# A change to a kernel

A Trainium2 kernel in raw Bass for eight cores. Each change is traced through the code before it is run; then its result is given, and at the end why.

## The inputs

From the reference program:

~~~python
D_MODEL = 2048
BATCH = 4
SEQ = 4096
DEPTH = 1
HEAD_DIM = 128
D_ATTN = D_MODEL // 2
N_ATTN_HEADS = D_ATTN // HEAD_DIM
D_GMLP = D_MODEL - D_ATTN
N_GMLP_HEADS = D_GMLP // HEAD_DIM
D_MIX = D_ATTN + D_GMLP
CHUNK = 128
Q_BLOCK = 128
D_FF = 4 * D_MODEL
EPS = 1e-6
def setup_inputs(seed: int = 0) -> dict:
    key = jax.random.key(seed)
    ks = jax.random.split(key, 20)
    L = DEPTH
    nrm = jax.random.normal
    x = nrm(ks[0], (BATCH, SEQ, D_MODEL), jnp.float32)
    norm_mix_g = 1.0 + 0.02 * nrm(ks[1], (L, D_MODEL), jnp.float32)
    w_qkv = nrm(ks[2], (L, D_MODEL, 3 * D_ATTN), jnp.float32) * D_MODEL ** -0.5
    w_f = nrm(ks[3], (L, D_MODEL, N_ATTN_HEADS), jnp.float32) * 0.1 * D_MODEL ** -0.5
    w_g = nrm(ks[4], (L, D_MODEL, 2 * D_GMLP), jnp.float32) * D_MODEL ** -0.5
    w_in = jnp.concatenate([w_qkv, w_f, w_g], axis=-1)
    b_f = jax.random.uniform(ks[5], (L, N_ATTN_HEADS), jnp.float32, 1.0, 5.0)
    gmlp_ln_g = 1.0 + 0.02 * nrm(ks[6], (L, D_GMLP), jnp.float32)
    gmlp_ln_b = 0.02 * nrm(ks[7], (L, D_GMLP), jnp.float32)
    w_s = nrm(ks[8], (L, N_GMLP_HEADS, CHUNK, CHUNK), jnp.float32) * CHUNK ** -0.5
    b_s = 1.0 + 0.1 * nrm(ks[9], (L, N_GMLP_HEADS, CHUNK), jnp.float32)
    attn_out_g = 1.0 + 0.02 * nrm(ks[10], (L, D_ATTN), jnp.float32)
    gmlp_out_g = 1.0 + 0.02 * nrm(ks[11], (L, D_GMLP), jnp.float32)
    w_out = nrm(ks[12], (L, D_MIX, D_MODEL), jnp.float32) * D_MIX ** -0.5
    norm_ffn_g = 1.0 + 0.02 * nrm(ks[13], (L, D_MODEL), jnp.float32)
    w_ff1 = nrm(ks[14], (L, D_MODEL, D_FF), jnp.float32) * D_MODEL ** -0.5
    w_ff2 = nrm(ks[15], (L, D_FF, D_MODEL), jnp.float32) * D_FF ** -0.5
    norm_final_g = 1.0 + 0.02 * nrm(ks[16], (D_MODEL,), jnp.float32)
    return {"x": x, "norm_mix_g": norm_mix_g, "w_in": w_in, "b_f": b_f,
            "gmlp_ln_g": gmlp_ln_g, "gmlp_ln_b": gmlp_ln_b, "w_s": w_s, "b_s": b_s,
            "attn_out_g": attn_out_g, "gmlp_out_g": gmlp_out_g, "w_out": w_out,
            "norm_ffn_g": norm_ffn_g, "w_ff1": w_ff1, "w_ff2": w_ff2,
            "norm_final_g": norm_final_g}
~~~

## The kernel

This version passes the check below. Parts that the changes do not touch are left out, as marked.

~~~python
import contextlib
import itertools
import numpy as np
import concourse.bass as bass
import concourse.mybir as mybir
from concourse.bass_utils import run_bass_kernel_spmd
F32 = mybir.dt.float32
BF16 = mybir.dt.bfloat16
U8 = mybir.dt.uint8
I32 = mybir.dt.int32
AF = mybir.ActivationFunctionType
ALU = mybir.AluOpType
# ... lines 13 to 15 left out
DM = 2048
NH = 8
DFF = 8192
NCH = 4
KC = DM // 128
DA = NH * 128
EC = 2 * NH
NOWN = NCH * 512
NTOT = 2 * NOWN
DIN = 5 * DA + NH
NT = 2 * NCH
NBLK = NTOT // 128
NDG = DM // 512
NFG = DFF // 2048
# ... lines 30 to 39 left out
        self.off = 0
        self.n = 0
    def alloc(self, name, shape, dtype):
        nb = (4 if dtype == F32 else 2) * int(np.prod(shape[1:]))
        off = (self.off + 31) // 32 * 32
        assert off + nb <= self.size, "SBUF arena overflow at %s: %d + %d > %d" % (name, off, nb, self.size)
        self.n += 1
        t = self.nc.alloc_sbuf_tensor_at("%s_%d" % (name, self.n), list(shape), dtype, offset=self.base + off)
        self.off = off + nb
        return t
class Chain:
    def __init__(self, e, sem):
        self.e, self.sem, self.n = e, sem, 0
    def did(self, ins):
        ins.then_inc(self.sem, 1)
        self.n += 1
    def settle(self):
        self.e.wait_ge(self.sem, self.n)
def build():
# ... lines 59 to 85 left out
    MTs = dscr("MTs", [EC, 128, NOWN])
# ... lines 87 to 98 left out
    for fg in range(NFG):
# ... lines 100 to 105 left out
    for fg in range(NFG):
# ... lines 107 to 113 left out
    def then_piece(name, by, upto, slot=None):
# ... lines 115 to 118 left out
        ring_order.append((name, slot, n_slot[slot], by, upto))
# ... lines 120 to 128 left out
    for tt in range(NCH):
        pieces_in_turn(["ff1_0_%d" % fq for fq in range(4)], "f1")
        for fg in range(NFG):
            if fg + 1 < NFG:
                pieces_in_turn(["ff1_%d_%d" % (fg + 1, fq) for fq in range(4)], "f1")
            if fg == NFG - 1 and tt + 1 < NCH:
                pieces_in_turn(out_names, "op")
            if fg == NFG - 1 and tt == NCH - 1:
# ... lines 137 to 145 left out
    def h2_banks(tt):
        return (0, 1) if tt == 0 else (4, 5)
    op_order = [by_block(tt == 0) for tt in range(NCH)]
    f2_order = [[by_block(tt == NCH - 1 and fg == NFG - 1) for fg in range(NFG)] for tt in range(NCH)]
    A = Arena(nc, 207 * 1024)
    ident_f = A.alloc("ident_f", [128, 128], F32)
    ident_b = A.alloc("ident_b", [128, 128], BF16)
# ... lines 153 to 157 left out
    g1col = A.alloc("g1col", [128, KC], F32)
    g2col = A.alloc("g2col", [128, KC], F32)
# ... lines 160 to 166 left out
    RR = A.alloc("RR", [128, 2, NOWN // 128], F32)
    RR0 = A.alloc("RR0", [128, 2, NOWN // 128], F32)
    rsA = A.alloc("rsA", [128, 32], F32)
# ... lines 170 to 175 stand in the diff
    hT = [A.alloc("hT%d" % i, [128, KC, 512], BF16) for i in range(4)]
    vst_off = A.off
    vst = A.alloc("vst", [128, NH, 4, 128], BF16)
# ... lines 179 to 185 stand in the diff
    A.off = ut_off
    xin_first = [A.alloc("xin_first%d" % i, [128, DM], F32) for i in range(2)]
    A.off = ut_end
    wsT = A.alloc("wsT", [128, NH, 128], BF16)
# ... lines 190 to 197 left out
    A.off = x_off
# ... lines 199 to 205 left out
    t1 = [A.alloc("t1_%d" % i, [128, 4, 128], F32) for i in range(2)]
    sqb = A.alloc("sqb", [128, 2, NH, 128], BF16)
    sq_end = A.off
    A.off = g_off
# ... lines 210 to 219 left out
    FH = A.alloc("FH", [128, 3, NH, NBLK // 2], BF16)
    NTB, NP = 3, 6
    g_end = A.off
    A.off = g_end
# ... lines 224 to 226 left out
    A.off = vst_off
    KT0 = [A.alloc("KT0_%d" % i, [128, 2, 512], BF16) for i in range(2)]
    V0 = [A.alloc("V0_%d" % i, [128, 2, 4, 128], BF16) for i in range(2)]
    A.off = ut_off + NH * 512 * 2
    Tb0 = [A.alloc("Tb0_%d" % i, [128, 512], F32) for i in range(NTB)]
    Lc0 = A.alloc("Lc0", [128, 512], F32)
    A.off = gv_off
    acc0 = [A.alloc("acc0_%d" % i, [128, 512], F32) for i in range(2)]
    an0 = [A.alloc("an0_%d" % i, [128, 512], F32) for i in range(2)]
    A.off = x_off
# ... lines 237 to 240 left out
    A.off = mark
# ... lines 242 to 249 left out
    A.off = hT_off
# ... lines 251 to 253 left out
    h2T = A.alloc("h2T", [128, KC, 512], BF16)
    A.off = h_off
# ... lines 256 to 264 left out
    A.off = gf_off
# ... lines 266 to 272 left out
    A.off = max(A.off, sq_end)
    rj_off = A.off
    junk2 = A.alloc("junk2", [128, DM], BF16)
    A.off = rj_off
    rtmp = [A.alloc("rtmp%d" % i, [128, 512], F32) for i in range(2)]
    st8 = A.alloc("st8", [128, 16], F32)
    A.off = at0_off
    xnb2 = [A.alloc("xnb2_%d" % i, [128, DM], BF16) for i in range(4)]
    A.off = at0_off
    ost_last = [A.alloc("ost_last%d" % i, [128, DM], F32) for i in range(2)]
    A.off = at1_off
    ost = [A.alloc("ost%d" % i, [128, DM], F32) for i in range(2)]
    A.off = at1_off
    wring.append(A.alloc("wring3", [128, 16, 512], BF16))
    A.off = x1_0_off
    wring.append(A.alloc("wring4", [128, 16, 512], BF16))
    KTu, Vu = [], []
    for i, off in enumerate((x1_0_off, x1_1_off)):
        A.off = off
# ... lines 292 to 303 left out
    ps = [nc.alloc_psum_tensor("ps%d" % i, [128, 512], F32) for i in range(8)]
    def psb(i):
        return ps[i][:].bitcast(BF16)
    PS_T, PS_R, PS_F = (0, 1), (2, 3, 4, 5), 6
# ... lines 308 to 317 left out
    for oi in range(NT):
# ... lines 319 to 323 left out
    for pi, t in q_order:
# ... lines 325 to 330 left out
        for pi in range(NPG):
# ... lines 332 to 343 left out
    PS_S, PS_O = ((0, 1), (2, 3)), ((6, 7), (4, 5))
# ... lines 345 to 381 left out
    for qi in range(NCH):
        banks = PS_S[min(qi, 1)]
        for k in range(n_steps(qi)):
            g = item_at(qi, k)
            if g is not None:
                s_no["S", g] = len(s_by)
                s_bank.append(banks[len(s_by) % len(banks)])
                s_by.append(("S", g + 1))
            u = unit_ending(qi, k - LAG)
            if u is not None:
                s_no["L", u] = len(s_by)
                s_bank.append(banks[len(s_by) % len(banks)])
                s_by.append(("L", u + 1))
    M_ALL = 2 * (NFG - 1) * 16 + 16
# ... lines 396 to 411 left out
    for tt in range(NCH - 1):
# ... lines 413 to 415 left out
    with contextlib.ExitStack() as es:
        def sem(name):
            return es.enter_context(nc.semaphore(name))
        s_cast = {name: sem("cast_" + name) for name in cast_order}
        s_const, s_gconst = sem("consts"), sem("gmlp_consts")
        s_w = {name: sem("w_" + name) for name in list(w_slot) + ["f"]}
        s_ring = [sem("ring%d" % i) for i in range(5)]
        s_x = [sem("xin%d" % i) for i in range(4)]
# ... lines 424 to 430 stand in the diff
        s_x1 = [sem("x1_%d" % i) for i in range(2)]
        s_out = [sem("out%d" % i) for i in range(2)]
        s_pool0, s_cst = sem("pool_consts"), sem("dve_consts")
        s_mm, s_f, s_tr = sem("group_done"), sem("f_done"), sem("transposed")
        s_mix, s_ssq = sem("mixed"), sem("ssq_done")
        s_evD, s_evA, s_fe, s_hT = sem("emptied_dve"), sem("emptied_act"), sem("f_emptied"), sem("hT_ready")
        s_sq, s_xn, s_dv = sem("x_squared"), sem("x_normed"), sem("dve_chain")
        s_vln, s_t1, s_gm, s_sqb, s_mw, s_ssqe = sem("vln"), sem("t1"), sem("gm"), sem("gm_squared"), sem("mst_written"), sem("ssq_emptied")
        s_lfe, s_lfl, s_cum, s_FH = sem("gate_exp"), sem("gate_log"), sem("gate_cum"), sem("FH_ready")
        s_ft, s_fsb = sem("F_transposed"), sem("F_copied")
        s_S, s_T, s_P, s_M, s_PV = sem("S"), sem("T"), sem("P"), sem("P_masked"), sem("PV")
        s_acc, s_sums, s_lnl = sem("P_added"), sem("sums"), sem("ln_sums")
        s_lc, s_an, s_pl, s_SQ, s_astw, s_ssqa = sem("Lc"), sem("an"), sem("pool_chain"), sem("SQ"), sem("ast"), sem("ssqa")
        s_RR = sem("RR")
        s_op, s_ope = sem("outproj"), sem("outproj_added")
# ... lines 446 to 451 stand in the diff
        N_SSQ = NCH * 4
        def projections_over(e):
# ... lines 454 to 458 left out
            e.wait_ge(s_mw, 2 * N_SSQ)
            e.wait_ge(s_ssqe, 2)
# ... lines 461 to 467 stand in the diff
                tt, b = ORDER[n // 4], n % 4
                src, r0 = (x_own, tt * 512) if tt < NCH else (x_ext, (tt - NCH) * 512)
                if n >= 6:
                    e.wait_ge(s_xn, n - 1)
                elif n >= 4:
# ... lines 473 to 476 left out
            for dst, src in ((par[:, 0:1], par_d[:]), (g1col[:], g1col_d[:]), (g2col[:], g2col_d[:]), (gacol[:], gacol_d[:]),
                             (ggcol[:], ggcol_d[:]), (bfb[:], bf_d[0:1, :].partition_broadcast(128)), (wsTf[:], wsT_d[:])):
                e.dma_start(out=dst, in_=src).then_inc(s_const, 16)
            for n in range(4, 4 * NT):
# ... lines 481 to 483 left out
            def fill_ring(upto):
                while ring[0] < min(upto, len(ring_order)):
                    name, slot, n, by, until = ring_order[ring[0]]
                    e.wait_ge(s_cast[name], 16)
                    if slot in last:
                        e.wait_ge(s_done[last[slot][0]], last[slot][1])
                    elif slot == 4:
                        e.wait_ge(s_fo, 4 * (NCH - 1))
                    else:
                        e.wait_ge(s_mm, use_done(*under[slot]))
                    e.dma_start(out=wring[slot][:], in_=pieces[name][0][:]).then_inc(s_ring[slot], 16)
                    last[slot] = (by, until)
                    ring[0] += 1
# ... lines 497 to 506 left out
                e.dma_start(out=values(u)[:, :, 0:4 * (qi + 1), :], in_=Vs[h].rearrange("p (x s) d -> p x s d", x=2)[:, :, 0:4 * (qi + 1), :]).then_inc(s_uv[i], 16)
            def load_merged(tt):
# ... lines 509 to 518 stand in the diff
                e.dma_start(out=x1b[tt % 2][:], in_=x_own[tt * 512:(tt + 1) * 512, :].rearrange("(b p) d -> p b d", p=128)).then_inc(s_x1[tt % 2], 16)
            def load_gfin(tt):
                n = tile_items[tt + 1][0] + tile_items[tt + 1][1]
# ... lines 522 to 527 left out
            e.wait_ge(s_xn, 4 * NT)
            e.wait_ge(s_tr, 8 * NT)
            e.wait_ge(s_vst, 16 * NT)
            for i in range(NPG):
                e.wait_ge(s_kst[i], 16 * (NT + 1))
# ... lines 533 to 544 left out
            fill_ring(2)
            load_merged(0)
            fill_ring(4)
# ... lines 548 to 550 left out
            pos = 4
            for tt in range(NCH):
                nxt = tt + 1 < NCH
                m0, m1 = m_range(tt)
                fill_ring(pos + 2)
                for m in range(M_ALL):
                    if nxt and tt >= 1 and m == m0 - 4:
                        load_unit(NH * (tt + 1))
                        load_unit(NH * (tt + 1) + 1)
                    if m % 4 == 3:
                        fill_ring(pos + m // 4 + 3)
                    for u in units_through[tt, m] if nxt else ():
                        if (u + 2) // NH == tt + 1:
                            load_unit(u + 2)
                    if nxt and m == m1 + 1:
                        load_x1(tt + 1)
                        load_gfin(tt)
                    if nxt and m == m1 + 4:
# ... lines 569 to 575 stand in the diff
            for i in range(2):
                e.wait_ge(s_out[i], 16 * (2 * NCH))
        @block.tensor
        def _(e):
# ... lines 580 to 588 left out
            def x_transpose(oi, b, half):
                n = 8 * oi + 2 * b + half
                e.wait_ge(s_xn, 4 * oi + b + 1)
                if n >= 2:
                    e.wait_ge(s_hT, n - 1)
                for c in range(8):
                    k = half * 8 + c
                    ins = e.transpose(out=psb(PS_T[half])[:, c * 128:(c + 1) * 128], in_=xnb[b][:, k * 128:(k + 1) * 128], identity=ident_b[:])
                ins.then_inc(s_tr, 1)
            def by_feature(kind, t, pi, j, hTt, i=None):
                n = use_no[kind, t, pi, j]
                name = "%s%d" % (kind, pi)
                e.wait_ge(s_w[name], 16)
                bank_free(n)
                for c in range(KC):
                    ins = e.matmul(ps[PS_R[n % 4]][:], lhsT=W[w_slot[name]][:, c, j * 128:(j + 1) * 128], rhs=hTt[:, c, :], start=(c == 0), stop=(c == KC - 1))
                    if c == KC - 1:
                        ins.then_inc(s_mm, 1)
# ... lines 607 to 609 left out
            def by_token(kind, t, pi, b, hTt):
                n = use_no[kind, t, pi, b]
                name = "%s%d" % (kind, pi)
                e.wait_ge(s_w[name], 16)
                bank_free(n)
                for c in range(KC):
                    ins = e.matmul(ps[PS_R[n % 4]][:], lhsT=hTt[:, c, b * 128:(b + 1) * 128], rhs=W[w_slot[name]][:, c, :], start=(c == 0), stop=(c == KC - 1))
                ins.then_inc(s_mm, 1)
            def mix(g):
                e.wait_ge(s_vln, g + 1)
                for hh in range(2):
                    bank = 7 if hh == 0 else PS_F
                    if g >= 1:
                        e.wait_ge(s_t1, 2 * (g - 1) + hh + 1)
                    else:
                        e.wait_ge(s_an, NH)
                    for j in range(4):
                        h = hh * 4 + j
                        ins = e.matmul(ps[bank][:, j * 128:(j + 1) * 128], lhsT=vln[g % 2][:, h * 128:(h + 1) * 128], rhs=wsT[:, h, :], start=True, stop=True)
                    ins.then_inc(s_mix, 1)
            def gm_squares(g):
# ... lines 631 to 633 left out
                for h in range(NH):
                    ins = e.matmul(ps[sq_bank(g)][:, g:g + 1], lhsT=sqb[:, g % 2, h, :], rhs=ones_b[:, 0:1], start=(h == 0), stop=(h == NH - 1))
                ins.then_inc(s_ssq, 1)
# ... lines 637 to 679 left out
            def attn_squares(qi):
                e.wait_ge(s_SQ, qi + 1)
                for b in range(4):
                    ins = e.matmul(ps[PS_S[min(qi, 1)][0]][:, b:b + 1], lhsT=SQ[min(qi, 1)][:, b * 128:(b + 1) * 128], rhs=ones_f[:, 0:1], start=True, stop=True)
                ins.then_inc(s_ssqa, 1)
# ... lines 685 to 687 left out
            for oi in range(NT):
                hTt = hT[oi % 4]
                e.wait_ge(s_hT, 8 * (oi + 1))
# ... lines 691 to 698 left out
                else:
                    e.wait_ge(s_fe, oi)
                for b in range(4):
                    for c in range(KC):
                        ins = e.matmul(ps[PS_F][:, b * NH:(b + 1) * NH], lhsT=hTt[:, c, b * 128:(b + 1) * 128], rhs=Wf[:, c, :],
                                       start=(c == 0), stop=(c == KC - 1))
                ins.then_inc(s_f, 1)
            for i, ((pi, t), j) in enumerate(itertools.product(q_order, range(4))):
                if i == 8:
                    e.wait_ge(s_fsb, 1)
                by_feature("q", t, pi, j, hT[t], i)
                if i == 3:
                    e.wait_ge(s_lfl, 1)
                    e.wait_ge(s_hT, 8 * NT)
                    e.matmul(ps[0][:, 0:NBLK * NH], lhsT=tri_f[:], rhs=LF[:].rearrange("p s h -> p (s h)"), start=True, stop=True).then_inc(s_cum, 1)
                    e.matmul(ps[1][:, 0:NBLK * NH], lhsT=ones_f[:], rhs=LF[:].rearrange("p s h -> p (s h)"), start=True, stop=True).then_inc(s_cum, 1)
                if i == 6:
                    e.wait_ge(s_FH, 1)
                    for x in range(3):
                        ins = e.matmul(ps[1][:, 256:384], lhsT=FH[:, x].rearrange("p h b -> p (h b)"), rhs=ident_b[:], start=(x == 0), stop=(x == 2))
                    ins.then_inc(s_ft, 1)
            for i in range(8):
                by_feature("u", 0, i // 4, i % 4, hT[0])
                if i == 4:
                    attn_squares(0)
            for g in range(N_SSQ):
                t, b = g // 4, g % 4
                for pi in range(NPG):
                    by_token("z", t, pi, b, hT[t])
                if t + 1 < NCH:
                    for i in (2 * b, 2 * b + 1):
                        by_feature("u", t + 1, i // 4, i % 4, hT[t + 1])
# ... lines 731 to 734 left out
            def outproj(tt):
# ... lines 736 to 742 left out
                for i, (dg, b) in enumerate(op_order[tt]):
# ... lines 744 to 751 left out
                    for c in range(NH):
                        ins = e.matmul(ps[pg][:], lhsT=mT[:, NH + c, b * 128:(b + 1) * 128], rhs=slot[dg][:, NH + c, 0:512], start=(c == 0), stop=(c == NH - 1))
                    ins.then_inc(s_op, 1)
                    if tt == 0 and i == 1:
                        mix(N_SSQ - 1)
                        gm_squares(N_SSQ - 2)
# ... lines 758 to 775 stand in the diff
                    for k in steps_at(tt, m, c // 5 - 1):
                        attn_step(tt + 1, k)
                if c == 15 and tt + 1 < NCH and m == M_ALL - 4:
                    attn_squares(tt + 1)
            def ff1(tt, fg, m0):
                if fg == 0:
                    e.wait_ge(s_h2T, 8 * (tt + 1))
                    e.wait_ge(s_ope, 16 * (tt + 1))
                for fq in range(4):
                    slot = piece()
                    for j in range(4):
                        n = (tt * NFG + fg) * 16 + fq * 4 + j
                        if n >= 2:
                            e.wait_ge(s_relu, n - 1)
                        for c in range(KC):
                            ins = e.matmul(ps[n % 2][:], lhsT=slot[:, c, j * 128:(j + 1) * 128], rhs=h2T[:, c, :], start=(c == 0), stop=(c == KC - 1))
                            if c == KC - 1:
                                ins.then_inc(s_f1, 1)
                            beside(tt, m0 + fq * 4 + j, c)
            def ff2(tt, fg, m0):
                e.wait_ge(s_aT, (tt * NFG + fg + 1) * 16)
                slot = {}
                for i, (dg, b) in enumerate(f2_order[tt][fg]):
                    n = (tt * NFG + fg) * 16 + i
# ... lines 800 to 802 left out
                        e.wait_ge(s_f2e, n - 1)
                    for c in range(16):
                        ins = e.matmul(ps[6 + n % 2][:], lhsT=aT[fg % 2][:, c, b * 128:(b + 1) * 128], rhs=slot[dg][:, c, 0:512], start=(c == 0), stop=(c == 15))
# ... lines 806 to 818 stand in the diff
                    if fg + 1 < NFG:
                        ff1(tt, fg + 1, 16 + 32 * fg)
                    if fg == NFG - 1 and tt + 1 < NCH:
# ... lines 822 to 824 left out
        def _(e):
            def x_square(oi, b):
                n = 4 * oi + b
                e.wait_ge(s_x_of[n], 16 * xin_load[n])
                if n >= 1:
                    e.wait_ge(s_sq, n)
                e.activation(out=junk[:], in_=xin_at[n][:], func=AF.Square, accum_out=st4[:, b:b + 1]).then_inc(s_sq, 1)
            n_kst = [0]
            def store_kst(dst, tile, pi):
# ... lines 834 to 836 left out
                e.dma_start(out=dst[pi * 4:(pi + 1) * 4, :, tile * 512:(tile + 1) * 512].rearrange("h p t -> p h t"), in_=kst[n % 2][:]).then_inc(s_kst[n % 2], 16)
            def from_bank(kind, t, pi, b, out, func):
                n = use_no[kind, t, pi, b]
# ... lines 840 to 842 left out
            def gm_square(g):
                if g >= 2:
                    e.wait_ge(s_ssq, g - 1)
                for hh in range(2):
                    e.wait_ge(s_gm, 2 * g + hh + 1)
                    e.activation(out=sqb[:, g % 2, hh * 4:(hh + 1) * 4, :], in_=t1[hh][:], func=AF.Square).then_inc(s_sqb, 1)
# ... lines 849 to 875 left out
            def unit_store(u):
                qi, h = u // NH, u % NH
                e.wait_ge(s_astw, u + 1)
# ... lines 879 to 890 stand in the diff
                else:
                    e.wait_ge(s_cst, 7)
# ... lines 893 to 900 stand in the diff
            e.activation(out=fe[:], in_=fe[:], func=AF.Ln, bias=1.0).then_inc(s_lfe, 1)
            for i in range(4 * len(q_order)):
                for j in range(3):
# ... lines 904 to 909 left out
            def u_gelu(t, i):
                if t == 1 and i == 0:
                    e.wait_ge(s_an, NH)
                if t >= 2 and i == 0:
                    e.wait_ge(s_gm, 8 * (t - 1))
# ... lines 915 to 921 stand in the diff
            e.wait_ge(s_astw, NH)
            e.wait_ge(s_sums, NH)
            for g in range(N_SSQ):
# ... lines 925 to 927 left out
                for pi in range(NPG):
                    from_bank("z", t, pi, b, gv[g % 2][:, pi * 512:(pi + 1) * 512], GELU)
# ... lines 930 to 953 left out
            def relu(tt, fg, m0):
# ... lines 955 to 958 left out
                for i in range(16):
                    if tt >= 1 and fg == 0 and 1 <= i <= 4:
                        out_store(tt - 1, i - 1)
                    n = (tt * NFG + fg) * 16 + i
# ... lines 963 to 969 left out
            def final_square(tt, b):
                e.wait_ge(s_f2e, 64 * tt + 48 + f2_order[tt][NFG - 1].index((NDG - 1, b)) + 1)
                if b >= 1:
                    e.wait_ge(s_fs, 4 * tt + b)
                elif tt + 1 < NCH:
# ... lines 975 to 983 left out
            for tt in range(NCH):
                for fg in range(NFG):
# ... lines 986 to 997 left out
        def _(e):
            own = Chain(e, s_dv)
            def rsqrt(dst, src, n, last):
# ... lines 1001 to 1003 left out
                own.did(e.tensor_scalar(out=dst.bitcast(I32), in0=ta.bitcast(I32), scalar1=-1.0, scalar2=float(0x5f3759df), op0=ALU.mult, op1=ALU.add))
                own.settle()
                for i in range(3):
                    own.did(e.tensor_tensor(out=tb, in0=dst, in1=dst, op=ALU.mult))
                    own.settle()
                    own.did(e.tensor_tensor(out=tb, in0=tb, in1=src, op=ALU.mult))
                    own.settle()
                    own.did(e.tensor_scalar(out=tb, in0=tb, scalar1=-0.5, scalar2=1.5, op0=ALU.mult, op1=ALU.add))
                    own.settle()
                    ins = e.tensor_tensor(out=dst, in0=dst, in1=tb, op=ALU.mult)
                    if i == 2 and last is not None:
                        ins.then_inc(last, 1)
                    else:
                        own.did(ins)
                        own.settle()
            def x_norm(oi, b):
                n = 4 * oi + b
                e.wait_ge(s_sq, n + 1)
                own.did(e.tensor_scalar(out=st4[:, b:b + 1], in0=st4[:, b:b + 1], scalar1=1.0 / DM, scalar2=EPS, op0=ALU.mult, op1=ALU.add))
                own.settle()
                rsqrt(st4[:, 4 + b:5 + b], st4[:, b:b + 1], 1, None)
# ... lines 1025 to 1037 stand in the diff
                n_kst[0] += 1
                if k >= 2 and j == 0:
                    e.wait_ge(s_kst[k % 2], 16 * (k // 2))
                n = use_no[kind, t, pi, j]
                e.wait_ge(s_mm, n + 1)
                e.tensor_copy(out=kst[k % 2][:, j, :], in_=ps[PS_R[n % 4]][:]).then_inc(s_evD, 1)
            def attn_step(qi, k):
                g = item_at(qi, k)
                if g is not None:
# ... lines 1047 to 1053 left out
                    e.scalar_tensor_tensor(out=Tb[late(u)][g % NTB][:, 0:N], in0=ps[s_bank[s_no["S", g]]][:, 0:N], scalar=SCALE, in1=Fqb[late(u)][u % 2][:, c0:c0 + N],
                                           op0=ALU.mult, op1=ALU.add).then_inc(s_T, 1)
# ... lines 1056 to 1061 left out
                if u is not None:
# ... lines 1063 to 1066 left out
                    e.tensor_tensor(out=an[late(u)][u % 2][:], in0=ps[PS_O[late(u)][u % 2]][:], in1=Lc[late(u)][:], op=ALU.mult).then_inc(s_an, 1)
            def attn_scale(qi):
                e.wait_ge(s_ssqa, qi + 1)
                src = RR0[:, 0, qi * 4:(qi + 1) * 4]
                own.did(e.tensor_scalar(out=src, in0=ps[PS_S[min(qi, 1)][0]][:, 0:4], scalar1=1.0 / DA, scalar2=EPS, op0=ALU.mult, op1=ALU.add))
# ... lines 1072 to 1074 left out
            e.tensor_copy(out=ident_b[:], in_=ident_f[:]).then_inc(s_cst, 1)
            e.tensor_copy(out=ones_b[:], in_=ones_f[:]).then_inc(s_cst, 1)
            e.tensor_scalar(out=tri_b[:], in0=tri_f[:], scalar1=3.0e38, scalar2=None, op0=ALU.mult).then_inc(s_cst, 1)
            e.memset(SSQ[:], 0.0).then_inc(s_cst, 1)
            for b in range(2):
                x_norm(0, b)
            e.wait_ge(s_const, 112)
            e.tensor_scalar(out=par[:, 1:2], in0=par[:, 0:1], scalar1=-1.0, scalar2=1.0, op0=ALU.mult, op1=ALU.add).then_inc(s_cst, 1)
            e.tensor_scalar(out=par[:, 2:3], in0=par[:, 0:1], scalar1=-1.0, scalar2=BIG, op0=ALU.add, op1=ALU.mult).then_inc(s_cst, 1)
            e.tensor_tensor(out=wsT[:], in0=wsTf[:], in1=tri_f[:].unsqueeze(1).to_broadcast([128, NH, 128]), op=ALU.mult).then_inc(s_cst, 1)
# ... lines 1085 to 1099 stand in the diff
            def gates():
                own.did(e.memset(Wc[:, :, 0, :], 0.0))
                own.did(e.memset(RUN[:, 0, :], 0.0))
# ... lines 1103 to 1118 left out
                own.did(e.scalar_tensor_tensor(out=BASE[:, 0:NCH, :], in0=CT[:, NCH:2 * NCH, :], scalar=par[:, 0:1], in1=RUN[:], op0=ALU.mult, op1=ALU.add))
                own.did(e.scalar_tensor_tensor(out=BASE[:, NCH:2 * NCH, :], in0=CT[:, 0:NCH, :], scalar=par[:, 1:2], in1=RUN[:], op0=ALU.mult, op1=ALU.add))
                own.settle()
                own.did(e.tensor_tensor(out=OFF[:], in0=Wc[:], in1=BASE[:].unsqueeze(2).to_broadcast([128, 2 * NCH, 4, NH]), op=ALU.add))
                own.settle()
                own.did(e.scalar_tensor_tensor(out=NEGF[:].rearrange("p s h -> p (s h)"), in0=ps[0][:, 0:NBLK * NH], scalar=-1.0,
                                               in1=OFF[:].rearrange("p c j h -> p (c j h)"), op0=ALU.mult, op1=ALU.subtract))
                own.settle()
                own.did(e.tensor_scalar(out=FTM[:], in0=NEGF[:, 0:NBLK // 2, :], scalar1=-1.0, scalar2=None, op0=ALU.mult))
# ... lines 1128 to 1143 left out
            def q_from_bank(i):
                pi, t = q_order[i // 4]
                to_kst("q", t, pi, i % 4)
                if i == 1:
                    e.wait_ge(s_lfe, 2)
                    e.tensor_scalar(out=LF[:].rearrange("p s h -> p (s h)"), in0=fe[:], scalar1=-1.0, scalar2=None, op0=ALU.mult).then_inc(s_lfl, 1)
# ... lines 1150 to 1162 left out
            def layernorm(g):
                t, b, gi = g // 4, g % 4, g % 2
                for pi in range(NPG):
                    e.wait_ge(s_evA, use_cnt[use_no["z", t, pi, b]])
                    own.did(e.bn_stats(out=bnst[:, pi, :], in_=gv[gi][:, pi * 512:(pi + 1) * 512]))
# ... lines 1168 to 1170 left out
                own.did(e.scalar_tensor_tensor(out=gv[gi][:], in0=gv[gi][:], scalar=bnag[:, 0:1], in1=lng_b[:], op0=ALU.subtract, op1=ALU.mult))
# ... lines 1172 to 1175 left out
                    e.wait_ge(s_mix, 2 * (g - 1))
                e.scalar_tensor_tensor(out=vln[gi][:], in0=gv[gi][:], scalar=bnag[:, 3:4], in1=lnb_b[:], op0=ALU.mult, op1=ALU.add).then_inc(s_vln, 1)
            def gate_u(g):
# ... lines 1179 to 1186 stand in the diff
                    bank = 7 if hh == 0 else PS_F
                    e.wait_ge(s_mix, 2 * g + hh + 1)
                    if g >= 1:
                        e.wait_ge(s_sqb, 2 * (g - 1) + hh + 1)
                        e.wait_ge(s_mw, 2 * (g - 1) + hh + 1)
                    e.tensor_tensor(out=t1[hh][:], in0=ps[bank][:].rearrange("p (j t) -> p j t", j=4), in1=bsb[:, hh * 4:(hh + 1) * 4, :],
                                    op=ALU.add).then_inc(s_t1, 1)
                for hh in range(2):
                    e.wait_ge(s_t1, 2 * g + hh + 1)
# ... lines 1196 to 1202 stand in the diff
            def gm_scale(g0, g1):
                e.wait_ge(s_ssq, g1)
                e.tensor_scalar(out=RR0[:, 1, g0:g1], in0=ps[sq_bank(g0)][:, g0:g1], scalar1=1.0 / DA, scalar2=EPS, op0=ALU.mult, op1=ALU.add).then_inc(s_ssqe, 1)
# ... lines 1206 to 1216 left out
            def outproj_add(tt):
# ... lines 1218 to 1220 left out
                for i, (dg, b) in enumerate(op_order[tt]):
# ... lines 1222 to 1225 left out
                    e.wait_ge(s_op, n + 1)
                    own.did(e.scalar_tensor_tensor(out=xs, in0=ps[pa][:], scalar=RR[:, 0, bi:bi + 1], in1=xs, op0=ALU.mult, op1=ALU.add))
                    own.settle()
                    e.scalar_tensor_tensor(out=xs, in0=ps[pg][:], scalar=RR[:, 1, bi:bi + 1], in1=xs, op0=ALU.mult, op1=ALU.add).then_inc(s_ope, 1)
# ... lines 1230 to 1233 left out
                    if tt == 0 and b >= 1:
# ... lines 1235 to 1238 left out
                        if b >= 2 and dg >= 2:
                            h2T_from_psum(0, b - 2, dg - 2)
            def x1_scale(tt, b, n):
                e.wait_ge(s_h2s, 4 * tt + b + n)
                own.did(e.tensor_scalar(out=st8[:, b:b + n], in0=st8[:, b:b + n], scalar1=1.0 / DM, scalar2=EPS, op0=ALU.mult, op1=ALU.add))
                own.settle()
                rsqrt(st8[:, 4 + b:4 + b + n], st8[:, b:b + n], n, None)
            def x1_norm(tt, b):
                if b == 0 and tt >= 1:
                    e.wait_ge(s_f2, (tt * NFG - 1) * 16)
                e.tensor_scalar(out=xnb2[b][:], in0=x1b[tt % 2][:, b, :], scalar1=st8[:, 4 + b:5 + b], scalar2=None, op0=ALU.mult).then_inc(s_h2n, 1)
            def h2T_from_psum(tt, b, half):
                e.wait_ge(s_tr2, 8 * tt + 2 * b + half + 1)
# ... lines 1252 to 1257 stand in the diff
                e.tensor_tensor(out=aT[fg % 2][:, i, :], in0=rtmp[n % 2][:], in1=rtmp[n % 2][:], op=ALU.mult).then_inc(s_aT, 1)
            def squares(tt, fg, m0):
                if fg == 1 and tt >= 1:
                    for i in range(2):
                        e.wait_ge(s_out[i], 16 * 2 * tt)
                if fg >= 2:
                    e.wait_ge(s_f2, (tt * NFG + fg - 1) * 16)
# ... lines 1265 to 1273 left out
            def ff2_add(tt, fg, m0):
                x1 = x1b[tt % 2]
                for i, (dg, b) in enumerate(f2_order[tt][fg]):
                    n = (tt * NFG + fg) * 16 + i
# ... lines 1278 to 1283 left out
                        attn_scale(tt + 1)
                    if fg == NFG - 1 and tt + 1 < NCH:
                        if i == 0:
# ... lines 1287 to 1294 stand in the diff
                        elif dg == 1:
                            final_out(tt, b - 1)
            def final_scale(tt, b, n):
                e.wait_ge(s_fs, 4 * tt + b + n)
                own.did(e.tensor_scalar(out=st8[:, 8 + b:8 + b + n], in0=st8[:, 8 + b:8 + b + n], scalar1=1.0 / DM, scalar2=EPS, op0=ALU.mult, op1=ALU.add))
                own.settle()
                rsqrt(st8[:, 12 + b:12 + b + n], st8[:, 8 + b:8 + b + n], n, None)
            def final_out(tt, b):
# ... lines 1303 to 1307 left out
                e.scalar_tensor_tensor(out=out_stage(tt, b)[:], in0=x1b[tt % 2][:, b, :], scalar=st8[:, 12 + b:13 + b], in1=gfin_b[:], op0=ALU.mult,
                                       op1=ALU.mult).then_inc(s_fo, 1)
            outproj_add(0)
            for half in range(2):
                h2T_from_psum(0, 2, half)
            x1_scale(0, 3, 1)
            x1_norm(0, 3)
            for half in range(2):
                h2T_from_psum(0, 3, half)
            for tt in range(NCH):
                squares(tt, 0, 0)
                for fg in range(NFG):
                    if fg + 1 < NFG:
                        squares(tt, fg + 1, 16 + 32 * fg)
                    if fg == NFG - 1 and tt + 1 < NCH:
# ... lines 1323 to 1329 left out
        def _(e):
# ... lines 1331 to 1378 left out
            def unit_out(u):
# ... lines 1380 to 1386 left out
                else:
                    chain.did(e.tensor_tensor(out=sq[:], in0=a[:], in1=a[:], op=ALU.mult))
                    chain.settle()
                    ins = e.tensor_tensor(out=squares[:], in0=squares[:], in1=sq[:], op=ALU.add)
                    if h == NH - 1:
                        ins.then_inc(s_SQ, 1)
# ... lines 1393 to 1396 left out
                e.tensor_scalar(out=ast[late(u)][u % 2][:], in0=a[:], scalar1=gacol[:, h:h + 1], scalar2=1.0, op0=ALU.mult, op1=ALU.mult).then_inc(s_astw, 1)
# ... lines 1398 to 1420 left out
def make_in_maps(x, norm_mix_g, w_in, b_f, gmlp_ln_g, gmlp_ln_b, w_s, b_s, attn_out_g, gmlp_out_g, w_out,
# ... lines 1422 to 1424 left out
    col = lambda v, n: f(np.asarray(v).reshape(n, 128).T)
# ... lines 1426 to 1460 left out
~~~

## The check

Each version is built for the chip and then run in the instruction-level simulator with its race detector on. The run must end, and the outputs must be finite and agree with the reference within bounds. A version can fail by a data race, a semaphore race, a deadlock, NaN or inf, wrong values, a read of memory that it has not written, or a refusal by the build. The simulator fills memory that was never written with NaN and refuses most reads of bytes that still belong to an earlier tile.

## Change 1, to the kernel above

~~~diff
--- before.py
+++ after.py
@@ -170,6 +170,7 @@
     rsB = A.alloc("rsB", [128, 32], F32)
     mark = A.off
     W = [A.alloc("W%d" % i, [128, KC, 512], BF16) for i in range(4)]
+    kst_off = A.off
     kst = [A.alloc("kst%d" % i, [128, 4, 512], BF16) for i in range(2)]
     Wf = A.alloc("Wf", [128, KC, NH], BF16)
     hT_off = A.off
@@ -179,7 +180,9 @@
     A.off = vst_off
     wsTf = A.alloc("wsTf", [128, NH, 128], F32)
     A.off = vst_off
-    mst = A.alloc("mst", [128, NH, 512], BF16)
+    mst = [A.alloc("mst0", [128, NH, 512], BF16)]
+    A.off = kst_off
+    mst.append(A.alloc("mst1", [128, NH, 512], BF16))
     ut_off = A.off
     uT = [A.alloc("uT%d" % i, [128, NH, 512], BF16) for i in range(2)]
     ut_end = A.off
@@ -424,7 +427,7 @@
         s_x_of = [s_x[n] if n < 4 else s_x[n % 2] for n in range(4 * NT)]
         s_kst = [sem("kst%d" % i) for i in range(2)]
         s_Fd = sem("F_stored")
-        s_vst, s_mst = sem("vst"), sem("mst")
+        s_vst, s_mst = sem("vst"), [sem("mst%d" % i) for i in range(2)]
         s_uk, s_uv, s_uq, s_uf = [[sem("unit_%s%d" % (k, i)) for i in range(2)] for k in ("k", "v", "q", "f")]
         s_ast = [sem("ast_out%d" % i) for i in range(2)]
         s_gfin, s_mT = sem("gfin"), sem("mT")
@@ -446,6 +449,7 @@
         s_f1, s_relu, s_aT = sem("ff1"), sem("relu"), sem("aT")
         s_f2, s_f2e = sem("ff2"), sem("ff2_added")
         s_h2s, s_h2n, s_tr2, s_h2T = sem("x1_squared"), sem("x1_normed"), sem("x1_transposed"), sem("h2T")
+        s_h2d = [sem("x1_turned%d" % b) for b in range(4)]
         s_fs, s_fo = sem("final_squared"), sem("final_out")
         block = es.enter_context(nc.Block())
         s_done = {"op": s_op, "f1": s_f1, "f2": s_f2}
@@ -461,7 +465,8 @@
             for i in range(2):
                 e.wait_ge(s_kst[i], 16 * (NT + NCH))
             e.wait_ge(s_vst, 16 * NT)
-            e.wait_ge(s_mst, 16 * NCH)
+            for i in range(2):
+                e.wait_ge(s_mst[i], 16 * NCH // 2)
         @block.sync
         def _(e):
             def load_x(n):
@@ -509,10 +514,15 @@
                 if tt >= 1:
                     e.wait_ge(s_f1, 64 * tt)
                 else:
-                    e.wait_ge(s_mst, 16)
+                    e.wait_ge(s_mst[0], 16)
                 for i in range(2):
                     e.wait_ge(s_ast[i], 16 * (NH // 2) * (tt + 1))
                 e.dma_start(out=mT[:], in_=MTs[:, :, tt * 512:(tt + 1) * 512].rearrange("c p t -> p c t")).then_inc(s_mT, 16)
+            def turn_x1(tt, b):
+                e.wait_ge(s_h2n, 4 * tt + b + 1)
+                if b == 0:
+                    e.wait_ge(s_op, 16 * (tt + 1))
+                e.dma_start(out=h2T[:, :, b * 128:(b + 1) * 128], in_=xnb2[b][:], transpose=True).then_inc(s_h2d[b], 16)
             def load_x1(tt):
                 if tt >= 1:
                     e.wait_ge(s_PV, unit_last[NH * (tt + 1) - 1] + 1)
@@ -569,7 +579,9 @@
                         load_merged(tt + 1)
                 pos += M_ALL // 4
                 if nxt:
-                    fill_ring(pos + 4)
+                    fill_ring(pos + 7)
+                    for b in range(4):
+                        turn_x1(tt + 1, b)
                     pos += 4
                 pos += 4
             fill_ring(len(ring_order))
@@ -758,18 +770,18 @@
                     if tt == 0 and i == 4:
                         gm_squares(N_SSQ - 1)
                     if tt == 0 and dg == NDG - 1 and b >= 1:
-                        x1_transpose(0, b - 1, 0)
-                        x1_transpose(0, b - 1, 1)
-            def x1_transpose(tt, b, half):
-                n = 8 * tt + 2 * b + half
-                e.wait_ge(s_h2n, 4 * tt + b + 1)
+                        x1_transpose(b - 1, 0)
+                        x1_transpose(b - 1, 1)
+            def x1_transpose(b, half):
+                n = 2 * b + half
+                e.wait_ge(s_h2n, b + 1)
                 if n >= 2:
                     e.wait_ge(s_h2T, n - 1)
                 elif n == 0:
                     e.wait_ge(s_ssqe, 2)
                 for c in range(8):
                     k = half * 8 + c
-                    ins = e.transpose(out=psb(h2_banks(tt)[half])[:, c * 128:(c + 1) * 128], in_=xnb2[b][:, k * 128:(k + 1) * 128], identity=ident_b[:])
+                    ins = e.transpose(out=psb(half)[:, c * 128:(c + 1) * 128], in_=xnb2[b][:, k * 128:(k + 1) * 128], identity=ident_b[:])
                 ins.then_inc(s_tr2, 1)
             def beside(tt, m, c):
                 if c in (5, 10, 15):
@@ -806,13 +818,11 @@
                         if c == 15:
                             ins.then_inc(s_f2, 1)
                         beside(tt, m0 + i, c)
-                    if fg == NFG - 1 and tt + 1 < NCH and 4 <= i < 12:
-                        x1_transpose(tt + 1, (i - 4) // 2, (i - 4) % 2)
             mix(N_SSQ - 2)
             gm_squares(N_SSQ - 3)
             outproj(0)
-            x1_transpose(0, 3, 0)
-            x1_transpose(0, 3, 1)
+            x1_transpose(3, 0)
+            x1_transpose(3, 1)
             for tt in range(NCH):
                 ff1(tt, 0, 0)
                 for fg in range(NFG):
@@ -879,12 +889,12 @@
                 e.dma_start(out=MTs[h, :, qi * 512:(qi + 1) * 512], in_=ast[late(u)][u % 2][:]).then_inc(s_ast[u % 2], 16)
             for b in range(4):
                 x_square(0, b)
+            x_square(1, 0)
             for oi, tt in enumerate(ORDER):
                 nxt = oi + 1 < NT
                 for pi in range(NPG):
                     if nxt:
-                        x_square(oi + 1, 2 * pi)
-                        x_square(oi + 1, 2 * pi + 1)
+                        x_square(oi + 1, 1 + pi)
                     store_kst(KTs, tt, pi)
                 if oi >= 1:
                     e.wait_ge(s_vst, 16 * oi)
@@ -893,8 +903,12 @@
                 for pi in range(NPG):
                     for b in range(4):
                         from_bank("v", oi, pi, b, vst[:, pi * 4:(pi + 1) * 4, b, :], AF.Copy)
+                        if nxt and pi == 0 and b == 2:
+                            x_square(oi + 1, 3)
                 e.wait_ge(s_evA, use_cnt[use_no["v", oi, NPG - 1, 3]])
                 e.dma_start(out=Vs[:, :, tt * 4:(tt + 1) * 4, :].rearrange("h p b d -> p h b d"), in_=vst[:]).then_inc(s_vst, 16)
+                if oi + 2 < NT:
+                    x_square(oi + 2, 0)
             e.wait_ge(s_fe, NT)
             e.activation(out=fe[:], in_=LF[:].rearrange("p s h -> p (s h)"), func=AF.Exp, scale=-1.0).then_inc(s_lfe, 1)
             e.wait_ge(s_lfe, 1)
@@ -915,7 +929,7 @@
                 from_bank("u", t, i // 4, i % 4, uT[t % 2][:, i, :], GELU)
             def gm_store(t):
                 e.wait_ge(s_mw, 8 * (t + 1))
-                e.dma_start(out=MTs[NH:2 * NH, :, t * 512:(t + 1) * 512].rearrange("h p t -> p h t"), in_=mst[:]).then_inc(s_mst, 16)
+                e.dma_start(out=MTs[NH:2 * NH, :, t * 512:(t + 1) * 512].rearrange("h p t -> p h t"), in_=mst[t % 2][:]).then_inc(s_mst[t % 2], 16)
             e.wait_ge(s_xn, 4)
             for i in range(8):
                 u_gelu(0, i)
@@ -1025,13 +1039,13 @@
                 if oi >= 1:
                     e.wait_ge(s_tr, 8 * (oi - 1) + 2 * b + 2)
                 e.tensor_scalar(out=xnb[b][:], in0=xin_at[n][:], scalar1=st4[:, 4 + b:5 + b], scalar2=None, op0=ALU.mult).then_inc(s_xn, 1)
-            def hT_from_psum(oi):
-                for b in range(4):
-                    for half in range(2):
-                        e.wait_ge(s_tr, 8 * oi + 2 * b + half + 1)
-                        e.tensor_tensor(out=hT[oi % 4][:, half * 8:half * 8 + 8, b * 128:(b + 1) * 128],
-                                        in0=psb(PS_T[half])[:, 0:1024].rearrange("p (c t) -> p c t", c=8),
-                                        in1=g1col[:, half * 8:half * 8 + 8].unsqueeze(2).to_broadcast([128, 8, 128]), op=ALU.mult).then_inc(s_hT, 1)
+            def hT_from_psum(oi, halves):
+                for i in halves:
+                    b, half = i // 2, i % 2
+                    e.wait_ge(s_tr, 8 * oi + i + 1)
+                    e.tensor_tensor(out=hT[oi % 4][:, half * 8:half * 8 + 8, b * 128:(b + 1) * 128],
+                                    in0=psb(PS_T[half])[:, 0:1024].rearrange("p (c t) -> p c t", c=8),
+                                    in1=g1col[:, half * 8:half * 8 + 8].unsqueeze(2).to_broadcast([128, 8, 128]), op=ALU.mult).then_inc(s_hT, 1)
             n_kst = [0]
             def to_kst(kind, t, pi, j):
                 k = n_kst[0] // 4
@@ -1085,15 +1099,20 @@
             e.wait_ge(s_cst, 7)
             for b in range(2, 4):
                 x_norm(0, b)
-            hT_from_psum(0)
+            hT_from_psum(0, range(8))
+            x_norm(1, 0)
             for oi, tt in enumerate(ORDER):
                 nxt = oi + 1 < NT
                 for i in range(8):
                     to_kst("k", oi, i // 4, i % 4)
-                    if nxt and i % 2 == 1:
-                        x_norm(oi + 1, i // 2)
+                    if nxt and i in (3, 6):
+                        x_norm(oi + 1, i // 3)
                 if nxt:
-                    hT_from_psum(oi + 1)
+                    hT_from_psum(oi + 1, range(3))
+                    x_norm(oi + 1, 3)
+                    hT_from_psum(oi + 1, range(3, 8))
+                if oi + 2 < NT:
+                    x_norm(oi + 2, 0)
                 e.wait_ge(s_f, oi + 1)
                 e.tensor_tensor(out=LF[:, tt * 4:(tt + 1) * 4, :], in0=ps[PS_F][:, 0:4 * NH].rearrange("p (b h) -> p b h", b=4),
                                 in1=bfb[:].unsqueeze(1).to_broadcast([128, 4, NH]), op=ALU.add).then_inc(s_fe, 1)
@@ -1179,8 +1198,11 @@
                 t, b = g // 4, g % 4
                 if b == 0:
                     e.wait_ge(s_evA, use_cnt[use_no["u", t, NPG - 1, 3]])
-                    if t >= 1:
-                        e.wait_ge(s_mst, 16 * t)
+                    if t >= 2:
+                        e.wait_ge(s_mst[t % 2], 16 * (t // 2))
+                    elif t == 1:
+                        for i in range(2):
+                            e.wait_ge(s_kst[i], 16 * (NT + NCH))
                     else:
                         e.wait_ge(s_vst, 16 * NT)
                 for hh in range(2):
@@ -1196,7 +1218,7 @@
                     e.tensor_tensor(out=t1[hh][:], in0=t1[hh][:], in1=uT[t % 2][:, hh * 4:(hh + 1) * 4, b * 128:(b + 1) * 128], op=ALU.mult).then_inc(s_gm, 1)
                 for hh in range(2):
                     e.wait_ge(s_gm, 2 * g + hh + 1)
-                    e.tensor_tensor(out=mst[:, hh * 4:(hh + 1) * 4, b * 128:(b + 1) * 128], in0=t1[hh][:],
+                    e.tensor_tensor(out=mst[t % 2][:, hh * 4:(hh + 1) * 4, b * 128:(b + 1) * 128], in0=t1[hh][:],
                                     in1=ggcol[:, hh * 4:(hh + 1) * 4].unsqueeze(2).to_broadcast([128, 4, 128]), op=ALU.mult).then_inc(s_mw, 1)
             e.wait_ge(s_gconst, 48)
             e.wait_ge(s_Fd, 16)
@@ -1252,6 +1274,10 @@
                 e.tensor_tensor(out=h2T[:, half * 8:half * 8 + 8, b * 128:(b + 1) * 128],
                                 in0=psb(h2_banks(tt)[half])[:, 0:1024].rearrange("p (c t) -> p c t", c=8),
                                 in1=g2col[:, half * 8:half * 8 + 8].unsqueeze(2).to_broadcast([128, 8, 128]), op=ALU.mult).then_inc(s_h2T, 1)
+            def h2T_scale(tt, b):
+                e.wait_ge(s_h2d[b], 16 * tt)
+                col = h2T[:, :, b * 128:(b + 1) * 128]
+                e.tensor_tensor(out=col, in0=col, in1=g2col[:].unsqueeze(2).to_broadcast([128, KC, 128]), op=ALU.mult).then_inc(s_h2T, 2)
             def square(tt, fg, i):
                 n = (tt * NFG + fg) * 16 + i
                 e.wait_ge(s_relu, n + 1)
@@ -1287,8 +1313,8 @@
                             x1_scale(tt + 1, 0, 4)
                         elif i < 5:
                             x1_norm(tt + 1, i - 1)
-                        elif i < 13:
-                            h2T_from_psum(tt + 1, (i - 5) // 2, (i - 5) % 2)
+                        elif i in (7, 9, 11, 13):
+                            h2T_scale(tt + 1, (i - 7) // 2)
                     if fg == NFG - 1 and tt == NCH - 1 and b >= 1:
                         if dg == 0:
                             final_scale(tt, b - 1, 1)
~~~

### Trace

**Step 1, the hunks in order.**
- Arena: `kst_off` is recorded. `mst` becomes two tiles, `mst0` at `vst_off` and `mst1` at `kst_off`. The next line, `ut_off = A.off`, is unchanged.
- Semaphores: `s_mst` becomes a pair, and four `s_h2d` are added. The final wait covers both `s_mst`.
- Sync queue: `load_merged(0)` waits on `s_mst[0]`. New `turn_x1` is a transposing DMA from `xnb2` to `h2T`. `fill_ring(pos + 4)` becomes `pos + 7`.
- TensorE: `x1_transpose` serves only tile 0.
- ScalarE: the square of b = 0 moves earlier, to the end of the previous iteration, that of b = 3 moves later, behind the second K store, and `gm_store` picks `mst[t % 2]`.
- VectorE: `hT_from_psum` is split, `x_norm` is moved, `gate_u` has new waits, and `h2T_scale` replaces copies out of PSUM.

**Step 2, the bytes of `mst1`.** `kst` is two tiles of 4·512·2 = 4096 B, so it covers `[kst_off, kst_off + 8192)`. `mst1` is 8·512·2 = 8192 B, exactly that range. W tiles are 16384 B each and their start is aligned to 32, so no padding enters. The size closes.

**Step 3, reuse of `kst` in time.** Does a K or Q store still read `kst` when `gate_u` for t = 1 writes `mst[1]`? K gives 8·2 = 16 stores and Q gives 4·2 = 8, so 24 in all and 12 per half. `e.wait_ge(s_kst[i], 16 * (NT + NCH))` is 16·12 = 192 on each half, which is all of them. t = 2 waits `s_mst[0] >= 16` and t = 3 waits `s_mst[1] >= 16`, each the store two tiles back. The final wait is 16·4//2 = 32. Closed.

**Step 4, what does `A.off` hold after `mst1`?** `alloc` ends with `self.off = off + nb`. Before the change, `mst` was allocated last at `vst_off`, so `ut_off = vst_off + 8192`, past `hT`. Now the last allocation is `mst1`, so `ut_off = A.off = kst_off + 8192`. The diff shows no reset of `A.off` between `mst.append(...)` and `ut_off = A.off`.
- `Wf` was allocated directly after `kst`, so `Wf` starts at `kst_off + 8192`, that is at `ut_off`. It holds 16·8·2 = 256 B.
- `hT[0]` follows at `ut_off + 256` and holds 16384 B.
- `uT[0]` covers `ut_off` to +8192: `Wf` and the first 7936 B of `hT[0]`.
- `uT[1]` covers +8192 to +16384, all of it in `hT[0]`.
- `ut_end` is `ut_off + 16384`, which is 256 B before the end of `hT[0]`.
- `wsT` (2048 B) lies on the last 256 B of `hT[0]` and the first 1792 B of `hT[1]`. The allocations after it continue into `hT[1]`; their exact places are in omitted lines.

**Step 5, who uses those bytes at the start?** `A.off = ut_off` followed by `xin_first` (two tiles of 8192 B) puts the first x tiles on `Wf` and `hT[0]`. x is loaded there by DMA, and `Wf` is also loaded by DMA with its own semaphore `s_w["f"]`. The line that loads `Wf` is left out, so its order against the x load cannot be read. The Trainium skill's page on DMA states that two DMAs are not ordered by sharing an engine or queue, so only a semaphore wait could separate them. Whichever of `Wf` and x is loaded first is overwritten, and is lost unless an unseen wait holds the second load behind its readers.

**Step 6, `wsT` in time.** VectorE writes `wsT` before `hT_from_psum(0, range(8))`. That call then writes `hT[0]`; its i = 7 (b = 3, half = 1) fills chunk 15, tokens 384 to 511, which are the last 256 B of `hT[0]` and the first 256 B of `wsT`. `hT_from_psum(1, ...)` overwrites the rest. No later line shown rewrites `wsT`, so on a chip `mix` would multiply by activations: wrong values even on a lucky order.

**Step 7, `uT[0]` against `hT[0]`.** TensorE runs `by_feature("u", 0, i // 4, i % 4, hT[0])` for i = 0..7, each reading all of `hT[0]` as `rhs`. ScalarE runs `u_gelu(0, i)`, writing `uT[0][:, i, :]`.
- i = 0 writes bytes 0 to 1023 of `ut_off`: `Wf` and the first 768 B of `hT[0]` chunk 0.
- TensorE may start group i = 1 and read that chunk as `rhs` while ScalarE empties group 0's bank. `bank_free(n)` concerns four banks cyclically, so group 1 does not wait for group 0's emptying.
- Middle trip, i = 4: ScalarE writes +4096 to +5119 while groups up to 7 read the same chunks.
- Later, `by_token("z", 0, pi, b, hT[0])` reads the overwritten bytes.

Nothing in the printed lines orders group 1's read against that write. This is an unordered write and read of one SBUF range.

**Step 8, remaining places, ScalarE and VectorE prologue.** `x_square(oi + 2, 0)` writes `st4[:, 0:1]`; could `x_norm(oi + 1, 0)` still need it? For n = 8, `load_x` waits `s_xn >= 7`, beyond the fifth norm, so the old value is used up. The square order by n stays 0, 1, 2, and so on, and `x_norm` follows the same order. This closes. For n = 4 the wait is in omitted lines.

**Step 9, `turn_x1` and `h2T_scale`.** The transpose is issued from the sync queue, 2-byte, into SBUF, with 128 partitions; only this queue is seen to transpose. `s_op >= 16 * (tt + 1)` orders it after the `ff1` reads of the old `h2T`, provided that tile's `outproj` follows them on TensorE; the call is in omitted lines. `h2T_scale(tt, b)` waits `16 * tt`, with one DMA per tile from tt = 1, so 16, 32, 48 agree. Four increments of 2 give 8 per tile, matching `s_h2T >= 8 * (tt + 1)`. No fault is found here.

**Step 10, forecast.** The layout fault of step 4 is certain, since `ut_off` now equals the address of `Wf`. Its consequences are the possible load collision of step 5, the lost `wsT` of step 6 and the unordered accesses of step 7. Wrong values would appear only in a comparison at the end, while the race detector meets conflicting accesses during the run. A data race is the expected first failure, with wrong values second.

Verdict before the run: it fails with a data race (chance of passing: 3 in 100).

### Result

The version failed with a data race.

~~~text
RaceCondition: Single-core race (core 0)
WRITE(Wf_27_69) without proper synchronization with prior op READ(xin_first0_38_80) which is Activation instruction #3, but this WRITE is only synchronized with Activation instructions through #0. The current op is SDMA packets on SWDGE queue 0 (qPoolDynamic) engines 0,1,2,3,4,5,6,7,8,9,10,11,12,13,14,15 (#4 on engine 0).
Prior Instruction I-19329 : ACT Activation out=[dt.bfloat16@junk_46_88_set:[[2048, 128], [1, 2048]], dt.float32@st4_41_83_set+2:[[8, 128], [1, 1]]] in=[dt.float32@xin_first0_38_80_set:[[2048, 128], [1, 2048]], 0, 1, 0] func=ActivationFunctionType.Square  update:S[x_squared]++1
Current Instruction I-30263 :  PL DMACopy out=[dt.bfloat16@Wf_27_69_set:[[128, 128], [8, 16], [1, 8]]] in=[dt.float32@w_in_set+3072:[[5128, 128], [656384, 16], [1, 8]]] queue=qPoolDynamic mode=Copy oob_is_err=True cce_op=AluOpType.bypass single_packet=False ant_dge_precooked=False  update:S[w_f]+=16
~~~

## Trying a fix

Steps 4 and 5 found this fault: `ut_off` became `kst_off + 8192`, the start of `Wf`. The SWDGE write of `Wf_27_69` thus meets Activation #3's read of `xin_first0_38_80`. The repair must save the end of `mst0` as `ut_off` and restore it after `mst1`.

~~~diff
--- before.py
+++ after.py
@@ -182,7 +182,8 @@
     A.off = vst_off
     mst = [A.alloc("mst0", [128, NH, 512], BF16)]
+    ut_off = A.off
     A.off = kst_off
     mst.append(A.alloc("mst1", [128, NH, 512], BF16))
-    ut_off = A.off
+    A.off = ut_off
     uT = [A.alloc("uT%d" % i, [128, NH, 512], BF16) for i in range(2)]
     ut_end = A.off
~~~

`ut_off` returns to `vst_off + 8192`, so `uT`, `xin_first`, `wsT` and everything after them regain their old addresses and the space total is unchanged. `mst1` still fills exactly the retired `kst` bytes. The remaining risk is a fault that the early race hid: another tenant of the `kst` bytes in left-out lines, the order of the transposes against the moved norms, or the transposing DMA. The printed waits for these close, so a pass is likely. Chance of passing: 86 in 100.

The patched version passed the check.

The run confirms that restoring `ut_off` removes the fault, and that no second one shows in the check; the patched version was not run on a chip. The patch cures the fault by layout, adds no wait and gives up nothing of the change. "The printed waits for these close" is too strong: the other tenants of the `kst` bytes and the call order of the transposes stand in left-out lines. The pass answers for those.

## Why change 1 failed

The rule is in the code: `alloc` ends with `self.off = off + nb`, so `ut_off = A.off` records the end of whichever tile was allocated last. Before the change that tile was `mst` at `vst_off`, and this order alone kept the tiles based on `ut_off` past `hT`.

The results on a chip would be wrong too. The Trainium skill's architecture page calls unsynchronized access to one memory a real hazard, and by the printed lines `hT` data overwrites `wsT` before `mix` reads it (not run).

The trace in hindsight. The forecast was right. Step 4 decided it and holds: `ut_off` equal to the address of `Wf`, with no reset of `A.off`.

Step 5 rested on left-out lines. It set the `Wf` load against the x load. The reported pair is that same DMA write against ScalarE's read of `xin_first0`, so the result shows that no wait orders that DMA after the read.

Step 7 rested partly on `bank_free`, whose body is left out. Its race and the lost `wsT` of step 6 were not reached in the failing run. The patched version has neither, since both came from the misplaced `ut_off`.

To carry over. When a buffer is added to an arena allocator by moving its offset back, check every later line that takes the running offset as a base. Compute the new address in bytes and list which live tiles it falls on.
